# A change to a kernel

A Trainium2 kernel in raw Bass. Each change is traced through the code before it is run; then its result is given, and at the end why.

## The inputs

From the reference program:

~~~python
D_MODEL = 2048
BATCH = 1
SEQ = 256
DEPTH = 2
HEAD_DIM = 128
ATTN_HEADS = 12
ATTN_WIDTH = ATTN_HEADS * HEAD_DIM
DILATION_PATTERNS = ((128, 1), (512, 4), (2048, 16))
ATTN_BLOCK = 128
CONV_WIDTH = 1536
CONV_KERNEL = 3
RET_HEADS = 12
RET_HEAD_DIM = 128
RET_WIDTH = RET_HEADS * RET_HEAD_DIM
RET_CHUNK = 128
ROPE_BASE = 10000.0
NORM_EPS = 1e-6
IN_WIDTHS = (ATTN_WIDTH, ATTN_WIDTH, ATTN_WIDTH, ATTN_WIDTH,
             CONV_WIDTH, CONV_WIDTH, CONV_WIDTH, CONV_WIDTH,
             RET_WIDTH, RET_WIDTH, RET_WIDTH, RET_WIDTH,
             D_MODEL, D_MODEL, D_MODEL)
N_IN = sum(IN_WIDTHS)
kernel_name = "hybrid_dilated_conv_retention_gated_merge"
_drawn_inputs = setup_inputs
def setup_inputs(seed: int = 0) -> dict:
    key = jax.random.key(seed)
    ks = jax.random.split(key, 11)
    f32 = jnp.float32
    x = jax.random.normal(ks[0], (BATCH, SEQ, D_MODEL), f32)
    pre_norm_g = 1.0 + 0.1 * jax.random.normal(ks[1], (DEPTH, D_MODEL), f32)
    post_norm_g = 1.0 + 0.1 * jax.random.normal(ks[2], (DEPTH, D_MODEL), f32)
    w_in = jax.random.normal(ks[3], (DEPTH, D_MODEL, N_IN), f32) * (D_MODEL ** -0.5)
    conv_w = jax.random.normal(ks[4], (DEPTH, CONV_KERNEL, CONV_WIDTH), f32) * (CONV_KERNEL ** -0.5)
    conv_b = 0.02 * jax.random.normal(ks[5], (DEPTH, CONV_WIDTH), f32)
    w_branch_a = jax.random.normal(ks[6], (DEPTH, ATTN_WIDTH, D_MODEL), f32) * (ATTN_WIDTH ** -0.5)
    w_branch_c = jax.random.normal(ks[7], (DEPTH, CONV_WIDTH, D_MODEL), f32) * (CONV_WIDTH ** -0.5)
    w_branch_r = jax.random.normal(ks[8], (DEPTH, RET_WIDTH, D_MODEL), f32) * (RET_WIDTH ** -0.5)
    w_out = jax.random.normal(ks[9], (DEPTH, D_MODEL, D_MODEL), f32) * (D_MODEL ** -0.5)
    return {"x": x, "pre_norm_g": pre_norm_g, "post_norm_g": post_norm_g, "w_in": w_in,
            "conv_w": conv_w, "conv_b": conv_b, "w_branch_a": w_branch_a,
            "w_branch_c": w_branch_c, "w_branch_r": w_branch_r, "w_out": w_out}
def setup_inputs(seed=0):
    import zlib
    import numpy as np
    out = dict(_drawn_inputs(seed))
    spreads = {}
    factors = {'conv_b': 3.398}
    for name, (base, spread) in spreads.items():
        noise = np.random.default_rng([zlib.crc32(name.encode()), seed]).standard_normal(out[name].shape)
        drawn = base * np.exp(spread * noise) if base else spread * noise
        out[name] = __import__('jax').numpy.asarray(drawn.astype(out[name].dtype))
    for name, factor in factors.items():
        out[name] = (out[name] * factor).astype(out[name].dtype)
    return out
~~~

## The kernel

This version passes the check below. Parts that the changes do not touch are left out, as marked.

~~~python
import math
from contextlib import ExitStack
import numpy as np
import concourse.bass as bass
from concourse import mybir
F32 = mybir.dt.float32
F32R = mybir.dt.float32r
ALU = mybir.AluOpType
ACT = mybir.ActivationFunctionType
AX_X = mybir.AxisListType.X
P = 128
DEPTH = 2
D_MODEL = 2048
SEQ = 256
TILES = SEQ // P
WIDTH = 1536
HEADS = WIDTH // P
DILATIONS = ((128, 1), (512, 4), (2048, 16))
ROPE_BASE = 10000.0
EPS = 1e-6
COLS = 512
HPB = COLS // P
GROUPS = WIDTH // COLS
OUT_BLOCKS = D_MODEL // COLS
KT = D_MODEL // P
KT_MIX = WIDTH // P
CHUNK = 4
HALF = 2
RAW_SLOTS = 4
SPLIT_SLOTS = 4
SIDE_BANKS = 4
MIXERS = ("attention", "conv", "retention")
SECTION = {"attention": {"q": 0, "k": 1, "v": 2, "z": 3},
           "conv": {"u": 4, "b": 5, "c": 6, "z": 7},
           "retention": {"q": 8, "k": 9, "v": 10, "z": 11}}
ROLES = {"attention": "vqkz", "conv": "ucbz", "retention": "vqkz"}
GATES_AT = 12 * GROUPS
STEPS = {"attention": TILES + TILES + HPB + HPB + HPB // 2 + TILES,
         "conv": TILES + TILES,
         "retention": TILES + TILES + HPB + HPB // 2 + TILES}
X_STEPS = TILES * KT // HPB
MERGE_STEPS = TILES * OUT_BLOCKS
CONST_PARTS = (("ident", P), ("log_count", 3 * P), ("causal", 3 * P), ("cos", TILES * 64),
               ("sin", TILES * 64), ("neg_sin", TILES * 64), ("gamma_q", TILES * HEADS),
               ("gamma_v", TILES * HEADS))
CONST_AT, CONST_COLS = {}, 0
# ... lines 47 to 49 left out
PARAM_COLS = KT + 4 * KT_MIX
def layer_blocks():
    blocks = []
    for b, mixer in enumerate(MIXERS):
# ... lines 54 to 64 left out
BLOCKS = layer_blocks()
NBLOCKS = len(BLOCKS)
FIRST_HALF = [0]
for _b in BLOCKS:
    FIRST_HALF.append(FIRST_HALF[-1] + _b[2] // HALF)
HALVES = FIRST_HALF[-1]
CHUNKS = HALVES * HALF // CHUNK
BLOCK_OF = [n for n, _b in enumerate(BLOCKS) for _ in range(_b[2] // HALF)]
PER_BLOCK_GROUP = len(ROLES["attention"])
MIXER_BLOCKS = PER_BLOCK_GROUP * GROUPS + 2 * OUT_BLOCKS
AHEAD = SPLIT_SLOTS
def split_before(j):
    return [0] if j == 0 else [2 * j - 1, 2 * j]
X_HALVES = 2 * OUT_BLOCKS - 1
EARLY = SPLIT_SLOTS
LAST = NBLOCKS - 1
X_ORDER = ((0, 0), (0, 1), (1, 0), (1, 1), (0, 2), (1, 2), (0, 3), (1, 3))
XT_PARTS = ((0, 2), (2, 4), (4, 8), (8, 12), (12, 16))
def first_block(mixer, g):
    return MIXER_BLOCKS * MIXERS.index(mixer) + PER_BLOCK_GROUP * g
def step0(mixer, g):
    before = X_STEPS
    for m in MIXERS[:MIXERS.index(mixer)]:
        before += GROUPS * STEPS[m]
    return before + g * STEPS[mixer]
MERGE_STEP0 = step0("retention", GROUPS)
SIDE_STEPS = MERGE_STEP0 + MERGE_STEPS
assert NBLOCKS % 2 == 0 and SIDE_STEPS % SIDE_BANKS == 0
assert HALVES % SPLIT_SLOTS == 0 and CHUNKS % RAW_SLOTS == 0
B = KT // HALF
def due(table, offset=0):
    out = {}
    for mixer, whats in table.items():
        for g in range(GROUPS):
            for what, at in whats:
                out.setdefault(FIRST_HALF[first_block(mixer, g)] + at + offset, []).append((what, mixer, g))
    return out
PE_DUE = due({
    "attention": [("q", 2 * B + 3), ("k", 3 * B + 2), ("scores", 3 * B + 4), ("probs", 4 * B + 2),
                  ("values", 4 * B + 4), ("out", 4 * B + 6)],
    "conv": [("prod", 2 * B + 2), ("out", 4 * B + 2)],
    "retention": [("q", 2 * B + 3), ("k", 3 * B + 3), ("scores", 3 * B + 5), ("values", 4 * B + 1),
                  ("out", 4 * B + 6)]})
ACT_DUE = due({
    "attention": [("q", 2 * B + 3), ("k", 3 * B + 2), ("exp", 3 * B + 5), ("probs", 4 * B + 2),
                  ("out", 4 * B + 6)],
    "conv": [("prod", 2 * B + 2), ("out", 4 * B + 2)],
    "retention": [("q", 2 * B + 3), ("k", 3 * B + 3), ("square", 4 * B + 1), ("out", 4 * B + 6)]}, AHEAD)
DVE_DUE = due({
    "attention": [("scores", 3 * B + 4), ("sums", 4 * B + 1), ("values", 4 * B + 4), ("out", 4 * B + 6)],
    "conv": [("conv0", 2 * B + 3), ("conv1", 2 * B + 4), ("conv2", 2 * B + 5), ("gate", 4 * B),
             ("out", 4 * B + 2)],
    "retention": [("scores", 3 * B + 5), ("values", 4 * B + 1), ("norm", 4 * B + 2),
                  ("gate", 4 * B + 3), ("out", 4 * B + 6)]}, AHEAD)
EVICT_DUE = {FIRST_HALF[n + 1] - 1 + AHEAD: n for n in range(NBLOCKS - 1)}
SQUARES_FROM = B
EVICT_DUE[SQUARES_FROM + OUT_BLOCKS + 2] = EVICT_DUE.pop(FIRST_HALF[1] - 1 + AHEAD)
MERGE_BLOCK0 = first_block("retention", GROUPS) + OUT_BLOCKS
MERGE_DUE = {FIRST_HALF[MERGE_BLOCK0 + j + 1] + 2: j for j in range(OUT_BLOCKS)}
MERGE_DRAIN_DUE = {h + AHEAD: j for h, j in MERGE_DUE.items()}
RESIDUAL_DUE = FIRST_HALF[MERGE_BLOCK0 + OUT_BLOCKS] + AHEAD + 1
def build(nc, x, xT, w_in, w_attention, w_conv, w_retention, w_out, post_g, params, consts, out):
# ... lines 127 to 135 left out
    with ExitStack() as ctx:
        def sb(name, shape, dt=F32):
            return ctx.enter_context(nc.sbuf_tensor(name, shape, dt))
        def sem(name):
            return ctx.enter_context(nc.semaphore(name))
# ... lines 141 to 151 left out
        q_sb = sb("q_sb", [P, TILES, COLS])
        k_sb = sb("k_sb", [P, TILES, COLS])
        z_sb = sb("z_sb", [P, TILES, COLS])
        qT = sb("qT", [P, HPB, SEQ])
        kT = sb("kT", [P, HPB, SEQ])
        prodT = sb("prodT", [P, HPB, 2 + SEQ])
        probs = sb("probs", [P, HPB, 3 * P])
# ... lines 159 to 163 left out
        ps = [ctx.enter_context(nc.psum_tensor(f"ps{i}", [P, COLS], F32)) for i in range(8)]
        def const(name):
            a, b = CONST_AT[name]
            return cst[:, a:b]
# ... lines 168 to 172 left out
        def pre_gain(l, k):
            return par_all[:, l * PARAM_COLS + k:l * PARAM_COLS + k + 1]
        def tap(l, i, ch):
            at = l * PARAM_COLS + KT + i * KT_MIX + ch
            return par_all[:, at:at + 1]
        def conv_bias(l, ch):
            return tap(l, 3, ch)
# ... lines 180 to 185 left out
        work2 = work[:, 0:2 * COLS].rearrange("p (s c) -> p s c", s=2)
# ... lines 187 to 193 left out
        drained = [sem(f"drained{i}") for i in range(SIDE_BANKS)]
# ... lines 195 to 201 left out
        tables_in = sem("tables_in")
# ... lines 203 to 217 left out
        inv_ready = sem("inv_ready")
        conv_steps = sem("conv_steps")
        conv_gated = sem("conv_gated")
        conv_trail = sem("conv_trail")
        o_squared = sem("o_squared")
        o_ssq_ready = sem("o_ssq_ready")
        o_mean = sem("o_mean")
        o_rstd_ready = sem("o_rstd_ready")
        ret_gated = sem("ret_gated")
        out_lead = sem("out_lead")
# ... lines 228 to 235 left out
        def chunk_landed(l, i):
            return raw_in[i % RAW_SLOTS], l * (16 * CHUNKS // RAW_SLOTS) + 16 * (i // RAW_SLOTS + 1)
        def done_half(l, h):
            return half_done, l * HALVES + (SPLIT_SLOTS + h + 1)
        def done_block(l, n):
            return done_half(l, FIRST_HALF[n + 1] - 1)
        def moved_out(l, n):
            return evicted[n % 2], l * (TILES * NBLOCKS // 2) + TILES * (n // 2 + 2)
        def bank_free(l, n):
            return evicted[n % 2], l * (TILES * NBLOCKS // 2) + TILES * (n // 2 + 1)
        def step_no(l, m):
            return l * SIDE_STEPS + m - X_STEPS
        def step_ready(l, m):
            return side_ready, step_no(l, m) + 1
        def step_drained(l, m):
            return drained[m % SIDE_BANKS], step_no(l, m) // SIDE_BANKS + 2
        def side_bank_free(l, m):
            return drained[m % SIDE_BANKS], step_no(l, m) // SIDE_BANKS + 1
        def x_no(t, j):
            return X_ORDER.index((t, j))
        def x_added(l, t, j):
            return x_new[j], (l - 1) * TILES + t + 1
        def y_in_place(l, t, j):
            n = LAST - OUT_BLOCKS + 1 + j
            return evicted[n % 2], l * (TILES * NBLOCKS // 2) + TILES * (n // 2 + 1) + t + 1
        def count(semaphore, per_layer):
            return lambda l, n: (semaphore, l * per_layer + n)
        group_no = {(m, g): GROUPS * i + g for i, m in enumerate(MIXERS) for g in range(GROUPS)}
        sig_tiles = count(sig_ready, TILES * 3 * GROUPS)
        rotated_tiles = count(rotated, 2 * TILES * GROUPS)
        lead_steps = count(out_lead, TILES * 3 * GROUPS + MERGE_STEPS)
        merged_tiles = count(merged_ready, 2 * TILES * OUT_BLOCKS)
        def lead_no(mixer, g, t):
            return TILES * group_no[mixer, g] + t + 1
        def merge_lead_no(j, t):
            return TILES * 3 * GROUPS + TILES * j + t + 1
        def bank(n, t):
            return ps[2 * (n % 2) + t]
        def side(m):
            return ps[4 + m % SIDE_BANKS]
        def tok(t):
            return slice(t * P, (t + 1) * P)
        def head(h):
            return slice(h * P, (h + 1) * P)
        def heads4(ap):
            return ap.rearrange("p (h c) -> p h c", h=HPB)
        block = ctx.enter_context(nc.Block())
        @block.sync
        def _(sp):
            def xT_load(part):
                a, b = XT_PARTS[part]
                sp.dma_start(xT_sb[:, a:b, :], xT[:, a:b, :]).then_inc(xT_in[part], 16)
            def raw_load(l, name, tiles, col, c, a, b, i, done):
                sp.dma_start(
                    raw[:, i % RAW_SLOTS, a * COLS:b * COLS].rearrange("p (k n) -> p k n", k=b - a),
                    weights[name][:, l * tiles + c * CHUNK + a:l * tiles + c * CHUNK + b, col:col + COLS],
                ).then_inc(done, 16)
            for l in range(DEPTH):
                for n, (name, col, tiles, _what) in enumerate(BLOCKS):
# ... lines 295 to 319 left out
        def _(pool):
            def wait(semaphore, value):
                pool.wait_ge(semaphore, value)
                pool.sem_inc(pool_passed, 1)
            def rstd(src, mean_sem, mean_value, dst, width, n):
                pool.tensor_scalar(dst, src, 1.0 / width, EPS, ALU.mult, ALU.add).then_inc(mean_sem, 1)
                pool.wait_ge(mean_sem, mean_value)
                return pool.tensor_tensor(dst, dst, exponent[:, 0:n], ALU.pow)
# ... lines 328 to 334 left out
            for l in range(DEPTH):
# ... lines 336 to 342 left out
                for g in range(GROUPS):
                    wait(o_ssq_ready, l * GROUPS + (g + 1))
                    rstd(o_ssq, o_mean, l * GROUPS + (g + 1), o_rstd, P, 8).then_inc(o_rstd_ready, 1)
                for t in range(TILES):
                    wait(y_sum_ready, TILES * l + t + 1)
# ... lines 348 to 351 left out
        def _(pe):
            def transposes(l, m, sources):
                pe.wait_ge(*side_bank_free(l, m))
                for i, s in enumerate(sources):
                    last = pe.transpose(side(m)[:, head(i)], s, ident)
                last.then_inc(side_ready, 1)
            def side_steps(l, what, mixer, g):
                m = step0(mixer, g)
                n0 = first_block(mixer, g)
                if what in ("q", "k"):
                    i = "qk".index(what)
                    pe.wait_ge(tables_in, 16)
                    if mixer == "attention":
                        pe.wait_ge(*moved_out(l, n0 + 1 + i))
                    else:
                        pe.wait_ge(*rotated_tiles(l, TILES * (2 * g + i + 1)))
                    src = (q_sb, k_sb)[i]
                    for t in range(TILES):
                        transposes(l, m + TILES * i + t, [src[:, t, head(h)] for h in range(HPB)])
                elif what == "prod":
                    pe.wait_ge(*moved_out(l, n0 + 1))
                    for t in range(TILES):
                        transposes(l, m + t, [q_sb[:, t, head(h)] for h in range(HPB)])
                elif what == "scores":
                    for i in range(2 * TILES):
                        pe.wait_ge(*step_drained(l, m + i))
                    for h in range(HPB):
                        s = m + 2 * TILES + h
                        pe.wait_ge(*side_bank_free(l, s))
                        if mixer == "attention":
                            pe.matmul(side(s)[:, 0:P], qT[:, h, 0:P], kT[:, h, 0:P], start=True, stop=True)
# ... lines 383 to 386 left out
                            pe.matmul(side(s)[:, SEQ:3 * P], kT[:, h, P:SEQ], qT[:, h, P:SEQ],
                                      start=True, stop=True).then_inc(side_ready, 1)
                elif what == "probs":
                    for h in range(HPB):
                        s = m + 2 * TILES + HPB + h
                        pe.wait_ge(exp_ready, l * (HPB * GROUPS) + (HPB * g + h + 1))
                        pe.wait_ge(*side_bank_free(l, s))
                        for i in range(3):
                            last = pe.transpose(side(s)[:, head(i)], probs[:, h, head(i)], ident)
                        last.then_inc(side_ready, 1)
                elif what == "values":
                    pe.wait_ge(*moved_out(l, n0))
                    s0 = m + STEPS[mixer] - TILES - HPB // 2
                    for i in range(HPB):
                        pe.wait_ge(*step_drained(l, s0 - HPB + i))
                    for i in range(HPB // 2):
                        pe.wait_ge(*side_bank_free(l, s0 + i))
                        for hh in range(2):
                            h = 2 * i + hh
# ... lines 406 to 409 left out
                            last = pe.matmul(o[:, P:2 * P], probsT[:, h, 2 * P:3 * P], v_sb[:, 1, head(h)],
                                             start=False, stop=True)
                        last.then_inc(side_ready, 1)
                elif what == "out":
                    s0 = m + STEPS[mixer] - TILES
                    if mixer == "attention":
                        for i in range(HPB // 2):
                            pe.wait_ge(*step_drained(l, s0 - HPB // 2 + i))
                    elif mixer == "conv":
                        pe.wait_ge(conv_gated, l * (TILES * GROUPS) + TILES * (g + 1))
                    else:
                        pe.wait_ge(ret_gated, l * GROUPS + (g + 1))
                    for t in range(TILES):
                        transposes(l, s0 + t, [z_sb[:, t, head(h)] for h in range(HPB)])
            def wait_stationary(l, n, k, tiles):
                kind, mixer, _role, j = BLOCKS[n][3]
                if n == 0 and l == 0:
                    pe.wait_ge(xT_trail, k + 1)
                elif n == 0 and k % HPB == 0:
                    for t in tiles:
                        pe.wait_ge(*step_drained(l, x_no(t, k // HPB)))
                elif kind == "branch" and j == 0 and k == 0:
                    if mixer == "conv":
                        pe.wait_ge(conv_trail, l * (TILES * GROUPS) + TILES * GROUPS)
                    else:
                        s = step0(mixer, GROUPS - 1) + STEPS[mixer] - TILES
                        for t in range(TILES):
                            pe.wait_ge(*step_drained(l, s + t))
                elif kind == "out" and j == 0 and k % HPB == 0:
                    for t in range(TILES):
                        pe.wait_ge(*step_drained(l, MERGE_STEP0 + TILES * (k // HPB) + t))
            def multiply(l, h, tiles=(0, 1)):
                n = BLOCK_OF[h]
# ... lines 443 to 470 left out
            def x_step(l, t, j):
                pe.wait_ge(*x_added(l, t, j))
                transposes(l, x_no(t, j), [gates[:, t, head(HPB * j + i)] for i in range(HPB)])
# ... lines 474 to 508 left out
        def _(act):
            def split_lead(l, h):
                i = h * HALF // CHUNK
                part = (h * HALF % CHUNK) * COLS
                if part == 0 or (l == 0 and h == 1):
                    act.wait_ge(*chunk_landed(l, i))
                act.wait_ge(half_done, l * HALVES + (h + 1))
                act.activation(w_lead[:, h % SPLIT_SLOTS, :], raw[:, i % RAW_SLOTS, part:part + HALF * COLS],
                               ACT.Copy).then_inc(lead_ready, 1)
# ... lines 518 to 546 left out
            def square_y(l, n, t):
                j = BLOCKS[n][3][3]
                act.activation(z_sb[:, t, :], bank(n, t)[:, :], ACT.Square, scale=D_MODEL ** -0.5,
                               accum_out=y_ssq[t][:, j:j + 1]).then_inc(y_squared, 1)
            def lead_of_step(l, s, dst):
                act.wait_ge(*step_ready(l, s))
                act.activation(dst, heads4(side(s)[:, :]), ACT.Copy).then_inc(out_lead, 1)
            def side_work(l, what, mixer, g):
                m = step0(mixer, g)
                if what in ("q", "k", "prod"):
                    i = 1 if what == "k" else 0
                    for t in range(TILES):
                        s = m + TILES * i + t
                        dst = prodT[:, :, 2 + t * P:2 + (t + 1) * P] if what == "prod" else (qT, kT)[i][:, :, tok(t)]
                        act.wait_ge(*step_ready(l, s))
                        act.activation(dst, heads4(side(s)[:, :]), ACT.Copy).then_inc(drained[s % SIDE_BANKS], 1)
                elif what == "exp":
                    act.wait_ge(neg_max_ready, l * GROUPS + (g + 1))
                    for h in range(HPB):
                        for t, cols in ((0, slice(0, P)), (1, slice(P, 3 * P))):
                            c = TILES * h + t
                            last = act.activation(probs[:, h, cols], probs[:, h, cols], ACT.Exp,
                                                  bias=neg_max[:, c:c + 1], accum_out=row_sum[:, c:c + 1])
                        last.then_inc(exp_ready, 1)
                elif what == "probs":
                    for h in range(HPB):
                        s = m + 2 * TILES + HPB + h
                        act.wait_ge(*step_ready(l, s))
                        act.activation(probsT[:, h, :], side(s)[:, 0:3 * P], ACT.Copy).then_inc(drained[s % SIDE_BANKS], 1)
                elif what == "square":
                    s0 = m + STEPS[mixer] - TILES - HPB // 2
                    for i in range(HPB // 2):
                        act.wait_ge(*step_drained(l, s0 + i))
                    act.activation(q_sb[:, :, :].rearrange("p a c -> p (a c)"),
                                   ret_o.rearrange("p h t e -> p (h t e)"), ACT.Square).then_inc(o_squared, 1)
                elif what == "out":
                    s0 = m + STEPS[mixer] - TILES
                    for t in range(TILES):
                        dst = oT_lead[:, HPB * g:HPB * (g + 1), tok(t)]
                        if mixer == "conv":
                            act.wait_ge(*step_drained(l, s0 + t))
                            act.activation(dst, heads4(work2[:, t, :]), ACT.Copy).then_inc(out_lead, 1)
                        else:
                            lead_of_step(l, s0 + t, dst)
            def x_lead_of(l, t, j):
                m = x_no(t, j)
                act.wait_ge(*step_ready(l, m))
                for i in range(HPB):
                    k = HPB * j + i
                    last = act.activation(hT_lead[:, k, tok(t)], side(m)[:, head(i)], ACT.Copy,
                                          scale=pre_gain(l, k))
                last.then_inc(x_lead, 1)
            def xT_lead_of(k):
                for part, (a, _b) in enumerate(XT_PARTS):
                    if k == a:
                        act.wait_ge(xT_in[part], 16)
                act.activation(hT_lead[:, k, :], xT_sb[:, k, :], ACT.Copy,
                               scale=pre_gain(0, k)).then_inc(xT_lead, 1)
# ... lines 605 to 682 left out
        def _(dve):
            def split_trail(l, h):
                i = h * HALF // CHUNK
                part = (h * HALF % CHUNK) * COLS
                s = h % SPLIT_SLOTS
                dve.wait_ge(lead_ready, l * HALVES + (h + 1))
                dve.tensor_tensor(w_trail[:, s, :], raw[:, i % RAW_SLOTS, part:part + HALF * COLS],
                                  w_lead[:, s, :].bitcast(F32), ALU.subtract).then_inc(trail_ready, 1)
# ... lines 691 to 697 left out
                        dve.wait_ge(*rotated_tiles(l, TILES * (2 * g + "qk".index(role)) + t))
# ... lines 699 to 755 left out
            def gain_y(l, n, t):
                j = BLOCKS[n][3][3]
                cols = slice(COLS * j, COLS * (j + 1))
                dve.tensor_tensor(merged[:, t, cols], bank(n, t)[:, :], post_gain[:, cols],
                                  ALU.mult).then_inc(evicted[n % 2], 1)
            def mean_y(l, t):
                dve.wait_ge(y_squared, l * (TILES * OUT_BLOCKS) + TILES * (OUT_BLOCKS - 1) + t + 1)
                dve.tensor_reduce(y_sum[:, t:t + 1], y_ssq[t], AX_X, ALU.add).then_inc(y_sum_ready, 1)
            def trail_of_step(l, s, lead_count, lead, dst):
                dve.wait_ge(*lead_steps(l, lead_count))
                dve.tensor_tensor(dst, heads4(side(s)[:, :]), lead.bitcast(F32),
                                  ALU.subtract).then_inc(drained[s % SIDE_BANKS], 1)
            def side_work(l, what, mixer, g):
                m = step0(mixer, g)
                n0 = first_block(mixer, g)
                if what == "scores":
                    for h in range(HPB):
                        s = m + 2 * TILES + h
                        dve.wait_ge(*step_ready(l, s))
                        if mixer == "attention":
                            dve.scalar_tensor_tensor(probs[:, h, :], side(s)[:, 0:3 * P], P ** -0.5,
                                                     const("log_count"), ALU.mult, ALU.add).then_inc(drained[s % SIDE_BANKS], 1)
                        else:
                            dve.tensor_tensor(probsT[:, h, :], side(s)[:, 0:3 * P], const("causal"),
                                              ALU.mult).then_inc(drained[s % SIDE_BANKS], 1)
                    if mixer == "attention":
                        for h in range(HPB):
                            dve.wait_ge(*step_drained(l, m + 2 * TILES + h))
                            dve.tensor_reduce(neg_max[:, TILES * h:TILES * h + 1], probs[:, h, 0:P], AX_X,
                                              ALU.max, negate=True)
                            last = dve.tensor_reduce(neg_max[:, TILES * h + 1:TILES * h + 2],
                                                     probs[:, h, P:3 * P], AX_X, ALU.max, negate=True)
                        last.then_inc(neg_max_ready, 1)
                elif what == "sums":
                    dve.wait_ge(exp_ready, l * (HPB * GROUPS) + HPB * (g + 1))
                    dve.reciprocal(row_inv, row_sum).then_inc(inv_ready, 1)
                elif what == "values" and mixer == "attention":
                    s0 = m + STEPS[mixer] - TILES - HPB // 2
                    dve.wait_ge(inv_ready, l * GROUPS + (g + 1))
                    dve.wait_ge(*moved_out(l, n0 + 3))
                    for i in range(HPB // 2):
                        dve.wait_ge(*step_ready(l, s0 + i))
                        for hh in range(2):
                            for t in range(TILES):
                                h = 2 * i + hh
                                last = dve.scalar_tensor_tensor(
                                    z_sb[:, t, head(h)], side(s0 + i)[:, head(2 * hh + t)],
                                    row_inv[:, TILES * h + t:TILES * h + t + 1], z_sb[:, t, head(h)],
                                    ALU.mult, ALU.mult)
                        last.then_inc(drained[(s0 + i) % SIDE_BANKS], 1)
                elif what == "values":
                    s0 = m + STEPS[mixer] - TILES - HPB // 2
                    for i in range(HPB // 2):
                        h = HPB * g + 2 * i
                        gq = gamma_q[:, h:h + 2, :].unsqueeze(3).to_broadcast((P, 2, TILES, P))
                        dve.wait_ge(*step_ready(l, s0 + i))
                        dve.tensor_tensor(ret_o[:, 2 * i:2 * i + 2, :, :],
                                          side(s0 + i)[:, :].rearrange("p (h t e) -> p h t e", h=2, t=TILES), gq,
                                          ALU.mult).then_inc(drained[(s0 + i) % SIDE_BANKS], 1)
                elif what == "norm":
                    dve.wait_ge(o_squared, l * GROUPS + (g + 1))
                    dve.tensor_reduce(o_ssq, q_sb[:, :, :].rearrange("p a (b e) -> p (a b) e", e=P), AX_X,
                                      ALU.add).then_inc(o_ssq_ready, 1)
                elif what == "gate" and mixer == "retention":
                    dve.wait_ge(o_rstd_ready, l * GROUPS + (g + 1))
                    dve.wait_ge(*moved_out(l, n0 + 3))
                    for h in range(HPB):
                        for t in range(TILES):
                            last = dve.scalar_tensor_tensor(
                                z_sb[:, t, head(h)], ret_o[:, h, t, :],
                                o_rstd[:, TILES * h + t:TILES * h + t + 1], z_sb[:, t, head(h)],
                                ALU.mult, ALU.mult)
                    last.then_inc(ret_gated, 1)
                elif what == "gate":
                    dve.wait_ge(*moved_out(l, n0 + 2))
                    dve.wait_ge(*moved_out(l, n0 + 3))
                    for t in range(TILES):
                        dve.tensor_tensor(z_sb[:, t, :], z_sb[:, t, :], k_sb[:, t, :],
                                          ALU.mult).then_inc(conv_gated, 1)
                elif what in ("conv0", "conv1", "conv2"):
                    i = int(what[-1])
                    if i == 0:
                        for t in range(TILES):
                            dve.wait_ge(*step_drained(l, m + t))
                    for c in range(HPB):
                        ch = HPB * g + c
                        src = prodT[:, c, 2 - i:2 - i + SEQ]
                        w = tap(l, 2 - i, ch)
                        if i == 0:
                            dve.tensor_scalar(kT[:, c, :], src, w, conv_bias(l, ch), ALU.mult,
                                              ALU.add).then_inc(conv_steps, 1)
                        else:
                            dve.wait_ge(conv_steps, l * (3 * HPB * GROUPS) + (HPB * (3 * g + i - 1) + c + 1))
                            dve.scalar_tensor_tensor(kT[:, c, :], src, w, kT[:, c, :], ALU.mult,
                                                     ALU.add).then_inc(conv_steps, 1)
                elif what == "out":
                    s0 = m + STEPS[mixer] - TILES
                    for t in range(TILES):
                        s = s0 + t
                        if mixer == "conv":
                            dve.wait_ge(*step_ready(l, s))
                            if t == 0:
                                dve.wait_ge(conv_steps, l * (3 * HPB * GROUPS) + 3 * HPB * (g + 1))
                            dve.tensor_tensor(heads4(work2[:, t, :]), heads4(side(s)[:, :]), kT[:, :, tok(t)],
                                              ALU.mult).then_inc(drained[s % SIDE_BANKS], 1)
                    for t in range(TILES):
                        lead = oT_lead[:, HPB * g:HPB * (g + 1), tok(t)]
                        dst = oT_trail[:, HPB * g:HPB * (g + 1), tok(t)]
                        if mixer == "conv":
                            dve.wait_ge(*lead_steps(l, lead_no(mixer, g, t)))
                            dve.tensor_tensor(dst, heads4(work2[:, t, :]), lead.bitcast(F32),
                                              ALU.subtract).then_inc(conv_trail, 1)
                        else:
                            trail_of_step(l, s0 + t, lead_no(mixer, g, t), lead, dst)
            def x_trail_of(l, t, j):
                m = x_no(t, j)
                dve.wait_ge(x_lead, (l - 1) * X_STEPS + (m + 1))
                for i in range(HPB):
                    k = HPB * j + i
                    last = dve.scalar_tensor_tensor(hT_trail[:, k, tok(t)], side(m)[:, head(i)],
                                                    pre_gain(l, k), hT_lead[:, k, tok(t)].bitcast(F32),
                                                    ALU.mult, ALU.subtract)
                last.then_inc(drained[m % SIDE_BANKS], 1)
            dve.sem_inc(trail_ready, 2 * RAW_SLOTS)
            dve.sem_inc(half_done, SPLIT_SLOTS)
# ... lines 881 to 886 left out
            def xT_trail_of(k):
                dve.wait_ge(xT_lead, k + 1)
                dve.scalar_tensor_tensor(hT_trail[:, k, :], xT_sb[:, k, :], pre_gain(0, k),
                                         hT_lead[:, k, :].bitcast(F32), ALU.mult, ALU.subtract).then_inc(xT_trail, 1)
            def add_y(l, t, j):
                cols = slice(COLS * j, COLS * (j + 1))
                dve.wait_ge(y_rstd_ready, TILES * l + t + 1)
                dve.wait_ge(residual_in[j], 16 * (l + 2))
                dve.wait_ge(*y_in_place(l, t, j))
                dve.scalar_tensor_tensor(gates[:, t, cols], merged[:, t, cols], y_rstd[:, t:t + 1],
                                         gates[:, t, cols], ALU.mult, ALU.add).then_inc(x_new[j], 1)
# ... lines 898 to 984 left out
def kernel(x, pre_norm_g, post_norm_g, w_in, conv_w, conv_b, w_branch_a, w_branch_c, w_branch_r, w_out):
    import concourse.bacc as bacc
    from concourse.bass_utils import run_bass_kernel_spmd
    def by_channel(a):
        a = np.asarray(a)
        return a.reshape(DEPTH, -1, P).transpose(2, 0, 1)
# ... lines 991 to 1001 left out
    aps = [nc.dram_tensor(k, v.shape, mybir.dt.from_np(v.dtype), kind="ExternalInput").ap()
           for k, v in arrays.items()]
    out = nc.dram_tensor("out", (SEQ, D_MODEL), F32, kind="ExternalOutput").ap()
# ... lines 1005 to 1008 left out
~~~

## The check

Each version is built for the chip and then run in the instruction-level simulator with its race detector on. The run must end, and the outputs must be finite and agree with the reference within bounds. A version can fail by a data race, a semaphore race, a deadlock, NaN or inf, wrong values, a read of memory that it has not written, or a refusal by the build. The simulator fills memory that was never written with NaN and refuses most reads of bytes that still belong to an earlier tile.

## Change 1, to the kernel above

~~~diff
--- before.py
+++ after.py
@@ -35,9 +35,9 @@
            "retention": {"q": 8, "k": 9, "v": 10, "z": 11}}
 ROLES = {"attention": "vqkz", "conv": "ucbz", "retention": "vqkz"}
 GATES_AT = 12 * GROUPS
-STEPS = {"attention": TILES + TILES + HPB + HPB + HPB // 2 + TILES,
-         "conv": TILES + TILES,
-         "retention": TILES + TILES + HPB + HPB // 2 + TILES}
+STEPS = {"attention": HPB + HPB + HPB // 2,
+         "conv": 0,
+         "retention": HPB + HPB // 2}
 X_STEPS = TILES * KT // HPB
 MERGE_STEPS = TILES * OUT_BLOCKS
 CONST_PARTS = (("ident", P), ("log_count", 3 * P), ("causal", 3 * P), ("cos", TILES * 64),
@@ -92,6 +92,9 @@
 assert NBLOCKS % 2 == 0 and SIDE_STEPS % SIDE_BANKS == 0
 assert HALVES % SPLIT_SLOTS == 0 and CHUNKS % RAW_SLOTS == 0
 B = KT // HALF
+SQ = 32
+QUADS = P // SQ
+TURNS = ((0, 3), (3, 6), (6, 9), (9, 12), (12, 14), (14, 16))
 def due(table, offset=0):
     out = {}
     for mixer, whats in table.items():
@@ -99,23 +102,23 @@
             for what, at in whats:
                 out.setdefault(FIRST_HALF[first_block(mixer, g)] + at + offset, []).append((what, mixer, g))
     return out
+def pieces(what, at):
+    return [(what + str(i), at + i) for i in range(len(TURNS))]
 PE_DUE = due({
-    "attention": [("q", 2 * B + 3), ("k", 3 * B + 2), ("scores", 3 * B + 4), ("probs", 4 * B + 2),
-                  ("values", 4 * B + 4), ("out", 4 * B + 6)],
-    "conv": [("prod", 2 * B + 2), ("out", 4 * B + 2)],
-    "retention": [("q", 2 * B + 3), ("k", 3 * B + 3), ("scores", 3 * B + 5), ("values", 4 * B + 1),
-                  ("out", 4 * B + 6)]})
+    "attention": [("scores", 3 * B + 6), ("probs", 4 * B + 4), ("values", 4 * B + 6)],
+    "conv": [],
+    "retention": [("scores", 3 * B + 6), ("values", 4 * B + 2)]})
 ACT_DUE = due({
-    "attention": [("q", 2 * B + 3), ("k", 3 * B + 2), ("exp", 3 * B + 5), ("probs", 4 * B + 2),
-                  ("out", 4 * B + 6)],
-    "conv": [("prod", 2 * B + 2), ("out", 4 * B + 2)],
-    "retention": [("q", 2 * B + 3), ("k", 3 * B + 3), ("square", 4 * B + 1), ("out", 4 * B + 6)]}, AHEAD)
+    "attention": [("exp", 3 * B + 7), ("probs", 4 * B + 4), ("out", 5 * B + 4)],
+    "conv": [("out", 4 * B + 6)],
+    "retention": [("square", 4 * B + 2), ("out", 5 * B + 2)]}, AHEAD)
 DVE_DUE = due({
-    "attention": [("scores", 3 * B + 4), ("sums", 4 * B + 1), ("values", 4 * B + 4), ("out", 4 * B + 6)],
-    "conv": [("conv0", 2 * B + 3), ("conv1", 2 * B + 4), ("conv2", 2 * B + 5), ("gate", 4 * B),
-             ("out", 4 * B + 2)],
-    "retention": [("scores", 3 * B + 5), ("values", 4 * B + 1), ("norm", 4 * B + 2),
-                  ("gate", 4 * B + 3), ("out", 4 * B + 6)]}, AHEAD)
+    "attention": pieces("q", 2 * B) + pieces("k", 3 * B) + [("scores", 3 * B + 6), ("sums", 4 * B + 3),
+                 ("values", 4 * B + 6)] + pieces("z", 4 * B + 7) + [("out", 5 * B + 5)],
+    "conv": pieces("prod", 2 * B) + [("conv0", 2 * B + 6), ("conv1", 2 * B + 7), ("conv2", 3 * B),
+             ("gate", 4 * B)] + pieces("z", 4 * B + 1) + [("product", 4 * B + 6), ("out", 4 * B + 7)],
+    "retention": pieces("q", 2 * B) + pieces("k", 3 * B) + [("scores", 3 * B + 6), ("values", 4 * B + 2),
+                  ("norm", 4 * B + 3), ("gate", 4 * B + 4)] + pieces("z", 4 * B + 5) + [("out", 5 * B + 3)]}, AHEAD)
 EVICT_DUE = {FIRST_HALF[n + 1] - 1 + AHEAD: n for n in range(NBLOCKS - 1)}
 SQUARES_FROM = B
 EVICT_DUE[SQUARES_FROM + OUT_BLOCKS + 2] = EVICT_DUE.pop(FIRST_HALF[1] - 1 + AHEAD)
@@ -218,7 +221,12 @@
         inv_ready = sem("inv_ready")
         conv_steps = sem("conv_steps")
         conv_gated = sem("conv_gated")
-        conv_trail = sem("conv_trail")
+        out_trail = sem("out_trail")
+        conv_product = sem("conv_product")
+        q_turned = sem("q_turned")
+        k_turned = sem("k_turned")
+        prod_turned = sem("prod_turned")
+        z_turned = sem("z_turned")
         o_squared = sem("o_squared")
         o_ssq_ready = sem("o_ssq_ready")
         o_mean = sem("o_mean")
@@ -265,6 +273,13 @@
         rotated_tiles = count(rotated, 2 * TILES * GROUPS)
         lead_steps = count(out_lead, TILES * 3 * GROUPS + MERGE_STEPS)
         merged_tiles = count(merged_ready, 2 * TILES * OUT_BLOCKS)
+        def turned(l, what, mixer, g):
+            if what == "prod":
+                return prod_turned, len(TURNS) * (l * GROUPS + g + 1)
+            if what == "z":
+                return z_turned, len(TURNS) * (l * 3 * GROUPS + group_no[mixer, g] + 1)
+            i = GROUPS * (mixer == "retention") + g
+            return {"q": q_turned, "k": k_turned}[what], len(TURNS) * (l * 2 * GROUPS + i + 1)
         def lead_no(mixer, g, t):
             return TILES * group_no[mixer, g] + t + 1
         def merge_lead_no(j, t):
@@ -277,6 +292,8 @@
             return slice(t * P, (t + 1) * P)
         def head(h):
             return slice(h * P, (h + 1) * P)
+        def out_source(mixer, t):
+            return heads4(work2[:, t, :]) if mixer == "conv" else qT[:, :, tok(t)]
         def heads4(ap):
             return ap.rearrange("p (h c) -> p h c", h=HPB)
         block = ctx.enter_context(nc.Block())
@@ -358,25 +375,11 @@
             def side_steps(l, what, mixer, g):
                 m = step0(mixer, g)
                 n0 = first_block(mixer, g)
-                if what in ("q", "k"):
-                    i = "qk".index(what)
-                    pe.wait_ge(tables_in, 16)
-                    if mixer == "attention":
-                        pe.wait_ge(*moved_out(l, n0 + 1 + i))
-                    else:
-                        pe.wait_ge(*rotated_tiles(l, TILES * (2 * g + i + 1)))
-                    src = (q_sb, k_sb)[i]
-                    for t in range(TILES):
-                        transposes(l, m + TILES * i + t, [src[:, t, head(h)] for h in range(HPB)])
-                elif what == "prod":
-                    pe.wait_ge(*moved_out(l, n0 + 1))
-                    for t in range(TILES):
-                        transposes(l, m + t, [q_sb[:, t, head(h)] for h in range(HPB)])
-                elif what == "scores":
-                    for i in range(2 * TILES):
-                        pe.wait_ge(*step_drained(l, m + i))
+                if what == "scores":
+                    pe.wait_ge(*turned(l, "q", mixer, g))
+                    pe.wait_ge(*turned(l, "k", mixer, g))
                     for h in range(HPB):
-                        s = m + 2 * TILES + h
+                        s = m + h
                         pe.wait_ge(*side_bank_free(l, s))
                         if mixer == "attention":
                             pe.matmul(side(s)[:, 0:P], qT[:, h, 0:P], kT[:, h, 0:P], start=True, stop=True)
@@ -387,8 +390,9 @@
                             pe.matmul(side(s)[:, SEQ:3 * P], kT[:, h, P:SEQ], qT[:, h, P:SEQ],
                                       start=True, stop=True).then_inc(side_ready, 1)
                 elif what == "probs":
+                    pe.wait_ge(tables_in, 16)
                     for h in range(HPB):
-                        s = m + 2 * TILES + HPB + h
+                        s = m + HPB + h
                         pe.wait_ge(exp_ready, l * (HPB * GROUPS) + (HPB * g + h + 1))
                         pe.wait_ge(*side_bank_free(l, s))
                         for i in range(3):
@@ -396,7 +400,7 @@
                         last.then_inc(side_ready, 1)
                 elif what == "values":
                     pe.wait_ge(*moved_out(l, n0))
-                    s0 = m + STEPS[mixer] - TILES - HPB // 2
+                    s0 = m + STEPS[mixer] - HPB // 2
                     for i in range(HPB):
                         pe.wait_ge(*step_drained(l, s0 - HPB + i))
                     for i in range(HPB // 2):
@@ -410,17 +414,6 @@
                             last = pe.matmul(o[:, P:2 * P], probsT[:, h, 2 * P:3 * P], v_sb[:, 1, head(h)],
                                              start=False, stop=True)
                         last.then_inc(side_ready, 1)
-                elif what == "out":
-                    s0 = m + STEPS[mixer] - TILES
-                    if mixer == "attention":
-                        for i in range(HPB // 2):
-                            pe.wait_ge(*step_drained(l, s0 - HPB // 2 + i))
-                    elif mixer == "conv":
-                        pe.wait_ge(conv_gated, l * (TILES * GROUPS) + TILES * (g + 1))
-                    else:
-                        pe.wait_ge(ret_gated, l * GROUPS + (g + 1))
-                    for t in range(TILES):
-                        transposes(l, s0 + t, [z_sb[:, t, head(h)] for h in range(HPB)])
             def wait_stationary(l, n, k, tiles):
                 kind, mixer, _role, j = BLOCKS[n][3]
                 if n == 0 and l == 0:
@@ -429,12 +422,8 @@
                     for t in tiles:
                         pe.wait_ge(*step_drained(l, x_no(t, k // HPB)))
                 elif kind == "branch" and j == 0 and k == 0:
-                    if mixer == "conv":
-                        pe.wait_ge(conv_trail, l * (TILES * GROUPS) + TILES * GROUPS)
-                    else:
-                        s = step0(mixer, GROUPS - 1) + STEPS[mixer] - TILES
-                        for t in range(TILES):
-                            pe.wait_ge(*step_drained(l, s + t))
+                    done = TILES * GROUPS * (MIXERS.index(mixer) + 1)
+                    pe.wait_ge(out_trail, l * (TILES * GROUPS * len(MIXERS)) + done)
                 elif kind == "out" and j == 0 and k % HPB == 0:
                     for t in range(TILES):
                         pe.wait_ge(*step_drained(l, MERGE_STEP0 + TILES * (k // HPB) + t))
@@ -553,14 +542,7 @@
                 act.activation(dst, heads4(side(s)[:, :]), ACT.Copy).then_inc(out_lead, 1)
             def side_work(l, what, mixer, g):
                 m = step0(mixer, g)
-                if what in ("q", "k", "prod"):
-                    i = 1 if what == "k" else 0
-                    for t in range(TILES):
-                        s = m + TILES * i + t
-                        dst = prodT[:, :, 2 + t * P:2 + (t + 1) * P] if what == "prod" else (qT, kT)[i][:, :, tok(t)]
-                        act.wait_ge(*step_ready(l, s))
-                        act.activation(dst, heads4(side(s)[:, :]), ACT.Copy).then_inc(drained[s % SIDE_BANKS], 1)
-                elif what == "exp":
+                if what == "exp":
                     act.wait_ge(neg_max_ready, l * GROUPS + (g + 1))
                     for h in range(HPB):
                         for t, cols in ((0, slice(0, P)), (1, slice(P, 3 * P))):
@@ -570,24 +552,23 @@
                         last.then_inc(exp_ready, 1)
                 elif what == "probs":
                     for h in range(HPB):
-                        s = m + 2 * TILES + HPB + h
+                        s = m + HPB + h
                         act.wait_ge(*step_ready(l, s))
                         act.activation(probsT[:, h, :], side(s)[:, 0:3 * P], ACT.Copy).then_inc(drained[s % SIDE_BANKS], 1)
                 elif what == "square":
-                    s0 = m + STEPS[mixer] - TILES - HPB // 2
+                    s0 = m + STEPS[mixer] - HPB // 2
                     for i in range(HPB // 2):
                         act.wait_ge(*step_drained(l, s0 + i))
                     act.activation(q_sb[:, :, :].rearrange("p a c -> p (a c)"),
                                    ret_o.rearrange("p h t e -> p (h t e)"), ACT.Square).then_inc(o_squared, 1)
                 elif what == "out":
-                    s0 = m + STEPS[mixer] - TILES
+                    if mixer != "conv":
+                        act.wait_ge(*turned(l, "z", mixer, g))
                     for t in range(TILES):
                         dst = oT_lead[:, HPB * g:HPB * (g + 1), tok(t)]
                         if mixer == "conv":
-                            act.wait_ge(*step_drained(l, s0 + t))
-                            act.activation(dst, heads4(work2[:, t, :]), ACT.Copy).then_inc(out_lead, 1)
-                        else:
-                            lead_of_step(l, s0 + t, dst)
+                            act.wait_ge(conv_product, l * (TILES * GROUPS) + TILES * g + t + 1)
+                        act.activation(dst, out_source(mixer, t), ACT.Copy).then_inc(out_lead, 1)
             def x_lead_of(l, t, j):
                 m = x_no(t, j)
                 act.wait_ge(*step_ready(l, m))
@@ -768,9 +749,11 @@
             def side_work(l, what, mixer, g):
                 m = step0(mixer, g)
                 n0 = first_block(mixer, g)
-                if what == "scores":
+                if what[:-1] in ("q", "k", "prod", "z"):
+                    turn(l, what[:-1], mixer, g, int(what[-1]))
+                elif what == "scores":
                     for h in range(HPB):
-                        s = m + 2 * TILES + h
+                        s = m + h
                         dve.wait_ge(*step_ready(l, s))
                         if mixer == "attention":
                             dve.scalar_tensor_tensor(probs[:, h, :], side(s)[:, 0:3 * P], P ** -0.5,
@@ -780,7 +763,7 @@
                                               ALU.mult).then_inc(drained[s % SIDE_BANKS], 1)
                     if mixer == "attention":
                         for h in range(HPB):
-                            dve.wait_ge(*step_drained(l, m + 2 * TILES + h))
+                            dve.wait_ge(*step_drained(l, m + h))
                             dve.tensor_reduce(neg_max[:, TILES * h:TILES * h + 1], probs[:, h, 0:P], AX_X,
                                               ALU.max, negate=True)
                             last = dve.tensor_reduce(neg_max[:, TILES * h + 1:TILES * h + 2],
@@ -790,7 +773,7 @@
                     dve.wait_ge(exp_ready, l * (HPB * GROUPS) + HPB * (g + 1))
                     dve.reciprocal(row_inv, row_sum).then_inc(inv_ready, 1)
                 elif what == "values" and mixer == "attention":
-                    s0 = m + STEPS[mixer] - TILES - HPB // 2
+                    s0 = m + STEPS[mixer] - HPB // 2
                     dve.wait_ge(inv_ready, l * GROUPS + (g + 1))
                     dve.wait_ge(*moved_out(l, n0 + 3))
                     for i in range(HPB // 2):
@@ -804,7 +787,7 @@
                                     ALU.mult, ALU.mult)
                         last.then_inc(drained[(s0 + i) % SIDE_BANKS], 1)
                 elif what == "values":
-                    s0 = m + STEPS[mixer] - TILES - HPB // 2
+                    s0 = m + STEPS[mixer] - HPB // 2
                     for i in range(HPB // 2):
                         h = HPB * g + 2 * i
                         gq = gamma_q[:, h:h + 2, :].unsqueeze(3).to_broadcast((P, 2, TILES, P))
@@ -835,8 +818,7 @@
                 elif what in ("conv0", "conv1", "conv2"):
                     i = int(what[-1])
                     if i == 0:
-                        for t in range(TILES):
-                            dve.wait_ge(*step_drained(l, m + t))
+                        dve.wait_ge(*turned(l, "prod", mixer, g))
                     for c in range(HPB):
                         ch = HPB * g + c
                         src = prodT[:, c, 2 - i:2 - i + SEQ]
@@ -848,25 +830,45 @@
                             dve.wait_ge(conv_steps, l * (3 * HPB * GROUPS) + (HPB * (3 * g + i - 1) + c + 1))
                             dve.scalar_tensor_tensor(kT[:, c, :], src, w, kT[:, c, :], ALU.mult,
                                                      ALU.add).then_inc(conv_steps, 1)
+                elif what == "product":
+                    dve.wait_ge(*turned(l, "z", mixer, g))
+                    dve.wait_ge(conv_steps, l * (3 * HPB * GROUPS) + 3 * HPB * (g + 1))
+                    for t in range(TILES):
+                        dve.tensor_tensor(heads4(work2[:, t, :]), qT[:, :, tok(t)], kT[:, :, tok(t)],
+                                          ALU.mult).then_inc(conv_product, 1)
                 elif what == "out":
-                    s0 = m + STEPS[mixer] - TILES
-                    for t in range(TILES):
-                        s = s0 + t
-                        if mixer == "conv":
-                            dve.wait_ge(*step_ready(l, s))
-                            if t == 0:
-                                dve.wait_ge(conv_steps, l * (3 * HPB * GROUPS) + 3 * HPB * (g + 1))
-                            dve.tensor_tensor(heads4(work2[:, t, :]), heads4(side(s)[:, :]), kT[:, :, tok(t)],
-                                              ALU.mult).then_inc(drained[s % SIDE_BANKS], 1)
                     for t in range(TILES):
                         lead = oT_lead[:, HPB * g:HPB * (g + 1), tok(t)]
                         dst = oT_trail[:, HPB * g:HPB * (g + 1), tok(t)]
-                        if mixer == "conv":
-                            dve.wait_ge(*lead_steps(l, lead_no(mixer, g, t)))
-                            dve.tensor_tensor(dst, heads4(work2[:, t, :]), lead.bitcast(F32),
-                                              ALU.subtract).then_inc(conv_trail, 1)
-                        else:
-                            trail_of_step(l, s0 + t, lead_no(mixer, g, t), lead, dst)
+                        dve.wait_ge(*lead_steps(l, lead_no(mixer, g, t)))
+                        dve.tensor_tensor(dst, out_source(mixer, t), lead.bitcast(F32),
+                                          ALU.subtract).then_inc(out_trail, 1)
+            def turn(l, what, mixer, g, piece):
+                n0 = first_block(mixer, g)
+                src = {"q": q_sb, "k": k_sb, "prod": q_sb, "z": z_sb}[what]
+                if what == "prod":
+                    dst, done = prodT[:, :, 2:], prod_turned
+                else:
+                    dst, done = {"q": (qT, q_turned), "k": (kT, k_turned), "z": (qT, z_turned)}[what]
+                if piece == 0:
+                    if what == "z" and mixer == "attention":
+                        for i in range(HPB // 2):
+                            dve.wait_ge(*step_drained(l, step0(mixer, g) + STEPS[mixer] - HPB // 2 + i))
+                    elif what == "z" and mixer == "conv":
+                        dve.wait_ge(conv_gated, l * (TILES * GROUPS) + TILES * (g + 1))
+                    elif what == "z":
+                        dve.wait_ge(ret_gated, l * GROUPS + (g + 1))
+                    elif mixer == "retention":
+                        dve.wait_ge(*rotated_tiles(l, TILES * (2 * g + "qk".index(what) + 1)))
+                    else:
+                        dve.wait_ge(*moved_out(l, n0 + 1 + (what == "k")))
+                a, b = TURNS[piece]
+                for n in range(a, b):
+                    i, j = n // QUADS, n % QUADS
+                    rows = src[SQ * i:SQ * (i + 1), :, :].rearrange("p t (h x) -> p t h x", h=HPB)
+                    turned_to = dst[SQ * j:SQ * (j + 1), :, :].rearrange("p h (t x) -> p t h x", t=TILES)
+                    last = dve.transpose(turned_to[:, :, :, SQ * i:SQ * (i + 1)], rows[:, :, :, SQ * j:SQ * (j + 1)])
+                last.then_inc(done, 1)
             def x_trail_of(l, t, j):
                 m = x_no(t, j)
                 dve.wait_ge(x_lead, (l - 1) * X_STEPS + (m + 1))
~~~

### Trace

1. Hunks in order.
- `STEPS` becomes attention 4+4+2 = 10, conv 0, retention 4+2 = 6.
- `SQ`, `QUADS`, `TURNS` are new; the due tables move and gain q/k/prod/z pieces on the DVE.
- `conv_trail` goes; `out_trail`, `conv_product`, `q_turned`, `k_turned`, `prod_turned`, `z_turned` arrive.
- `turned` and `out_source` are new; `out_source` reads `qT` or `work2`.
- PE: the q/k/prod/out branches go; scores waits on `turned`; probs gains `tables_in`; `wait_stationary` uses `out_trail`.
- ACT: the drains into `qT`, `kT`, `prodT` go; out reads SBUF.
- DVE: `turn` and `product` are added; conv0 and out are rewritten.

2. Step numbers. X_STEPS = 2*16/4 = 8, attention 30, conv 0, retention 18, merge 8: SIDE_STEPS = 64, a multiple of 4, so the assert holds and `step_no % 4` equals `m % 4`. Attention g=0 has scores at m = 8..11, probs 12..15, values 16..17; g=1 starts at 18. PE issues scores (3B+6), probs (4B+4), values (4B+6), so bank order follows step order. In "values", `step_drained(l, s0 - HPB + i)` names 12..15 for attention and the four scores for retention. Both are the intended producers.

3. Is every 32x32 block turned? `TURNS` covers n = 0..15. n=0 is i=j=0; n=7 is i=1, j=3; n=15 is i=j=3. For n=7 the source is partitions 32..63, columns h*128+96..127, and the destination is partitions 96..127, columns t*128+32..63. The shapes are both [32, 2, 4, 32]. The Trainium skill (VectorE: DVE Perf Modes) says the DVE transposes 32x32 blocks independently, SBUF to SBUF; the loop places each block itself. There is one input, so the two-input quadrant hazard does not arise. The `prodT[:, :, 2:]` slice leaves columns 0 and 1 alone.

4. Counts. Each piece increments once, six per turn. `q_turned` for attention g=0, layer 0 waits 6; retention g=2, layer 0 waits 36; layer 1 starts at 42. `z_turned` ends layer 0 at 54. `out_trail` gains 2 per group: branch waits are 6, 12, 18, then 24 in layer 1. These meet the increments exactly.

5. Can PE and DVE block each other? B = 8. PE scores at half 3B+6 need k5 at DVE index 3B+5+4; splitting that half needs PE done through 3B+5, which is earlier. Attention z5 and ACT out share index 5B+4, and the DVE out follows at 5B+5. Conv product and ACT out share 4B+6, the same form as the earlier conv out. The block order is left out in `layer_blocks`; `MERGE_BLOCK0` places the branch blocks after four others for retention, so the printed lines show no cycle there.

6. Is `qT` overwritten while being read? Attention z0 waits on the drained values, and DVE had waited `step_ready` for every score, so PE's reads of `qT` are over. The ACT read is finished before DVE's trail, through `lead_steps`. The next q turn is at 6B, after the out at 5B+5. For retention, ACT's "square" into `q_sb` waits for drained values, which DVE issues after the q turn, and PE needed `turned` q first. `kT` follows the same chain.

7. Are the same-engine reads on DVE fenced? conv0 waits on `prod_turned`; product waits on `z_turned` and `conv_steps`; out waits on `lead_steps`, whose ACT producer waited on z or product. The z turns wait on `drained`, `conv_gated` or `ret_gated`. These close. `work2` now stays live until index 4B+7, the index of the next block's eviction; evict is partly left out, so nothing is concluded.

8. `v_sb` is now read by attention values at PE half 4B+6, while the next v eviction is due at index 4B+7+AHEAD. `done_block` for that block is PE half 4B+7, issued behind the values matmuls. The tensor-engine page of the Trainium skill says matmuls complete in program order, so a consumer that waits for the block sees the values reads finished. The evict body itself is left out.

9. Removed waits. The deleted q/k branch contained `pe.wait_ge(tables_in, 16)`, `moved_out`, `rotated_tiles`, and the bank waits inside `transposes`. `moved_out` and `rotated_tiles` reappear in `turn`. `tables_in` reappears only at the head of PE "probs", where it covers `ident`.

10. Who else reads the tables before that? `CONST_PARTS` puts `log_count` and `causal` in the same `cst` array as `ident`. DVE "scores" for attention reads `const("log_count")` in `dve.scalar_tensor_tensor(probs[:, h, :], side(s)[:, 0:3 * P], P ** -0.5, const("log_count"), ...)`. Its only printed wait is `step_ready(l, s)`.

11. Before the change the chain was: `tables_in` reaches 16, PE transposes q, ACT drains, PE scores, `side_ready`, DVE scores. The table load was therefore ordered before DVE's read of `log_count`.

12. After it, for l=0, g=0, h=0: PE scores wait `turned` q and k (value 6 each), then `side_bank_free`, then multiply. `turned` descends from `moved_out`, which descends from the projection, weights and `xT`. None of those printed edges includes `tables_in`. PE first waits on it in "probs", which needs `exp_ready`, which needs `neg_max_ready`, which needs the DVE score read itself. The wait has moved downstream of the read.

13. Could another DMA order it? The Trainium skill on DMA states that DMAs on one queue are not ordered in completion and that only the full semaphore count shows the data landed. `raw_in` or `xT_in` counts are thus no substitute. DVE setup and its main loop are left out in part and could hold a separate wait; the printed `side_work` scores path holds none.

14. Later readers (`causal`, `gamma_q`, retention tables) come after attention "probs" on PE, and DVE values wait on PE steps behind it, so they inherit the order. Only the first attention scores stand exposed.

15. Weighing: indices, counts, transpose geometry and buffer reuse close. The remaining fault is the DVE read of `log_count` against the table DMA's write, with no printed edge between them. The load would probably land early, so values need not be wrong; the detector would be expected to report the unordered pair. The uncertainty is an unseen DVE wait. The forecast is a data race.

Verdict before the run: it fails with a data race (chance of passing: 36 in 100).

### Result

The version failed with a data race.

~~~text
RaceCondition: Single-core race (core 0)
WRITE(qT) without proper synchronization with prior op READ(qT) which is DVE instruction #140, but this WRITE is only synchronized with DVE instructions through #138.
Prior Instruction I-18408 : DVE TensorTensor wait:S[out_lead]>=1 out=[dt.float32r@oT_trail_set:[[3072, 128], [256, 4], [1, 128]]] in=[dt.float32@qT_set:[[1024, 128], [256, 4], [1, 128]], dt.float32@oT_lead_set:[[3072, 128], [256, 4], [1, 128]]] op=AluOpType.subtract  update:S[out_trail]++1
Current Instruction I-18418 : DVE StreamTranspose wait:S[evicted1]>=8 out=[dt.float32@qT_set:[[1024, 32], [128, 2], [256, 4], [1, 32]]] in=[dt.float32@q_sb_set:[[1024, 32], [128, 8], [1, 32]]] 
~~~

## Trying a fix

The message names DVE #140, the "out" subtraction that reads `qT` after `out_lead` >= 1, so attention g=0, t=0. The writer is the `dve.transpose` in `turn` from `q_sb`, g=1, piece 0, whose only printed wait is `moved_out` (`evicted1` >= 8). That proves DVE completion only through #138. Formerly ACT filled `qT` and "out" read PSUM; `out_source` now makes "out" read `qT`. Step 6 relied on the out at 5B+5 preceding the q turn at 6B, but issue order does not complete the read. A repair must wait for every earlier group's `out_trail` before a turn writes `qT`: `TILES * group_no` plus 18 per layer. Placed in `turn`, it serves attention and retention q and also the conv z turn, which follows attention g=2 or another conv group.

~~~diff
--- before.py
+++ after.py
@@ -852,4 +852,7 @@
                     dst, done = {"q": (qT, q_turned), "k": (kT, k_turned), "z": (qT, z_turned)}[what]
                 if piece == 0:
+                    if what in ("q", "z"):
+                        earlier = TILES * group_no[mixer, g]
+                        dve.wait_ge(out_trail, l * (TILES * GROUPS * len(MIXERS)) + earlier)
                     if what == "z" and mixer == "attention":
                         for i in range(HPB // 2):
~~~

For attention g=1 the wait is `out_trail` >= 2, which both subtractions of g=0 supply before the q turn is issued. Layer 1 starts at 18, exactly layer 0's total, so no wait asks for a later increment. Later increments follow the wait on DVE. The wait at zero is trivial. The remaining risk is `work2`, now live until 4B+7, against evictions partly left out, and the table ordering, which this run did not report before the `qT` race. Chance of passing: 77 in 100.

The patched version passed the check.

The pass confirms that the waits at piece 0 in `turn` close the reported pair and that their counts can be met; it was not run on a chip. The patch cures the fault with a real completion wait and keeps the turns on DVE. The cause's "must wait for every earlier group's `out_trail`" asks too much: conv "out" reads `work2`, not `qT`. The waits before attention and retention z turns repeat the q turn's. No run tested the conv z wait alone.

## Why change 1 failed

By the message, program order on DVE does not count as ordering for the race detector: a wait or an explicit drain must carry the read's completion to the next write. Before the change no printed DVE instruction touched `qT`: ACT wrote it, PE read it, and DVE "out" read `side(s)`.

On a chip the harm is unclear: the Vector page has a drain after each op, but says an op that is not held may start earlier, and it measures only read-after-write.

The trace in hindsight. Right outcome, wrong cause: the trace blamed `log_count` and `tables_in` (steps 9 to 15). The patched version leaves those waits unchanged and passed, so that doubt is settled for the check; any covering wait lies in left-out lines, which steps 13 and 15 conceded. The failing run refutes step 14's "Only the first attention scores stand exposed".

Step 6's indices are right, but they give only issue order on DVE.

Step 15 is false for the same reason: "buffer reuse close" and "The remaining fault is the DVE read of `log_count`". The reuse of `qT` was open.

Step 7 checked only reads after writes, not the write after the read.

To carry over. When a change makes one engine both the last reader and the next writer of a reused buffer, look for a semaphore wait, direct or through a chain, from that read's completion to the next write; due-table order on the same DVE queue does not satisfy the race detector.
